# A change to a kernel

A Trainium2 kernel in Tile for eight cores. Each change is traced through the code before it is run; then its result is given, and at the end why.

## The inputs

From the reference program:

~~~python
D_MODEL = 1024
BATCH = 1
SEQ = 512
DEPTH = 1
CHUNK = 64
N_META = 16
META_PAD = CHUNK - N_META
Q_BLOCK = 128
FOX_HEADS = 8
FOX_HEAD_DIM = 64
FOX_WIDTH = FOX_HEADS * FOX_HEAD_DIM
GDN_HEADS = 8
GDN_HEAD_DIM = 64
GDN_WIDTH = GDN_HEADS * GDN_HEAD_DIM
GDN_CONV = 4
D_FF = 2816
FFN_CONV = 3
IN_SPLITS = (3 * FOX_WIDTH, FOX_HEADS, 3 * GDN_WIDTH, GDN_WIDTH, GDN_HEADS, GDN_HEADS, 2 * D_MODEL)
IN_WIDTH = 3 * FOX_WIDTH + FOX_HEADS + 4 * GDN_WIDTH + 2 * GDN_HEADS + 2 * D_MODEL
RMS_EPS = 1e-6
NEG_INF = -1e30
kernel_name = "hybrid_fox_gdn_convffn_meta"
_first_inputs = setup_float32
_narrow_inputs = setup_float32
~~~

The reference program's inputs, by name, type and shape, before any split over the cores:

~~~text
x: bfloat16 [1, 512, 1024]
meta_tokens: bfloat16 [16, 1024]
w_in: bfloat16 [1, 1024, 5656]
fgt_bias: bfloat16 [1, 8]
gdn_conv_w: bfloat16 [1, 4, 1536]
gdn_a_log: bfloat16 [1, 8]
gdn_dt_bias: bfloat16 [1, 8]
gdn_norm_w: bfloat16 [1, 64]
gate_bias: bfloat16 [1, 2048]
w_branch_fox: bfloat16 [1, 512, 1024]
w_branch_gdn: bfloat16 [1, 512, 1024]
w_out: bfloat16 [1, 1024, 1024]
norm_mix_w: bfloat16 [1, 1024]
norm_ffn_w: bfloat16 [1, 1024]
ffn_w_up: bfloat16 [1, 1024, 5632]
ffn_conv_w: bfloat16 [1, 3, 5632]
ffn_conv_b: bfloat16 [1, 5632]
ffn_w_down: bfloat16 [1, 2816, 1024]
norm_final_w: bfloat16 [1024]
~~~

## The kernel

This version passes the check below.

~~~python
import numpy as np
import ml_dtypes
from concourse import mybir
import concourse.bass as bass
BF = mybir.dt.bfloat16
F = mybir.dt.float32
AF = mybir.ActivationFunctionType
OP = mybir.AluOpType
GROUPS = [list(range(8))]
EPS = 1e-6
NEG = -1e30
P = 106
NB = 5
T = P * NB
HALF = [(0, 3), (3, 2)]
KA = 6
LEVELS = (2, 4, 8, 16, 32, 64)
def input_shard_spec():
    return {}
def _consts():
    i = np.arange(128)
    p, f = i[:, None], i[None, :]
    ident = (p == f).astype(np.float32)
    blocks = [np.where(f > p, NEG, 0.0),
              np.where(f < p, NEG, 0.0),
              -(((p % 2 == 0) & (f == p + 1)).astype(np.float32))]
    for b in LEVELS:
        m = (((p // b) % 2 == 1) & (f // b == p // b - 1)).astype(np.float32)
        blocks.append(-m.T)
    eye = np.zeros((128, 192))
    eye[:64, 64:128] = np.eye(64)
    blocks.append(eye)
    cb = np.concatenate(blocks, 1).astype(ml_dtypes.bfloat16)
    triu = (p <= f).astype(np.float32)
    stril = (p > f).astype(np.float32)
    pair = (p % 64 == f % 64).astype(np.float32)
    cf = np.concatenate([triu, stril, pair], 1).astype(ml_dtypes.bfloat16)
    return ident.astype(ml_dtypes.bfloat16), cb, cf
def kernel(tc, ins, outs, dbg=None):
    nc = tc.nc
    out = outs[0]
    V, S, G, PE, SP = nc.vector, nc.scalar, nc.gpsimd, nc.tensor, nc.sync
    ci_np, cb_np, cf_np = _consts()
    ci_d = nc.inline_tensor(ci_np, name="ci_tab")
    cb_d = nc.inline_tensor(cb_np, name="cb_tab")
    cf_d = nc.inline_tensor(cf_np, name="cf_tab")
    pid = SP.partition_id()
    with tc.sbuf_pool(name="sb", bufs=1) as sb, tc.sbuf_pool(name="wk", bufs=2) as wk, \
            tc.psum_pool(name="pp", bufs=6) as pp, tc.psum_pool(name="pq", bufs=1) as pq:
        def ps(shape, dt=F, name="ps"):
            return pp.tile(shape, dt, tag="ps", name=name)
        def mm(o, l, r, start=True, stop=True):
            PE.matmul(o, l, r, start=start, stop=stop, skip_group_check=True)
        x = ins["x"][0]
        meta = ins["meta_tokens"]
        w_in = ins["w_in"][0]
        identb_t = sb.tile([128, 128], BF, name="identb")
        cb = sb.tile([128, cb_np.shape[1]], BF, name="cb")
        cfb = sb.tile([128, 384], BF, name="cfb")
        identf_t = sb.tile([128, 128], F, name="identf")
        cf = sb.tile([128, 384], F, name="cf")
        S.dma_start(out=identb_t[:], in_=ci_d[:, :])
        junkA = sb.tile([128, 1024], BF, name="junkA")
        wz = sb.tile([128, 128], BF, name="wz")
        V.memset(wz[:], 0.0)
        xt = [sb.tile([P, 1024], BF, name=f"xt{b}") for b in range(NB)]
        V.memset(xt[4][96:P, :], 0.0)
        SP.dma_start(out=xt[0][0:16], in_=meta[:, :])
        SP.dma_start(out=xt[0][16:P], in_=x[0:90, :])
        for b in range(1, NB):
            n = min(P, 528 - b * P)
            SP.dma_start(out=xt[b][0:n], in_=x[b * P - 16:b * P - 16 + n, :])
        prowm = sb.tile([8, 128], BF, name="prowm")
        S.dma_start(out=prowm[:], in_=ins["norm_mix_w"][0].rearrange("(k p) -> k p", p=128))
        prow = sb.tile([32, 192], BF, name="prow")
        V.memset(prow[:], 0.0)
        def wload(name, cols):
            n = sum(c[1] for c in cols)
            t = sb.tile([128, 8, n], BF, name=name)
            o = 0
            for off, c in cols:
                SP.dma_start(out=t[:, :, o:o + c], in_=w_in[:, bass.ds(off, c)].rearrange("(k p) c -> p k c", p=128))
                o += c
            return t
        w_gqk = wload("w_gqk", [(pid * 64 + 1544, 64), (pid * 64 + 1544 + 512, 64)])
        w_nat = wload("w_nat", [(pid + 3592, 1), (pid + 3600, 1), (pid + 1536, 1), (pid * 64 + 3080, 64), (pid * 64 + 1024, 64)])
        hs = sb.tile([128, 4], BF, name="hs")
        V.memset(hs[:], 0.0)
        SP.dma_start(out=prow[0:4, :].rearrange("t (i c) -> t i c", i=3), in_=ins["gdn_conv_w"][0].rearrange("t (i c) -> t i c", i=3)[:, :, bass.ds(pid * 64, 64)])
        w_vq = wload("w_vq", [(pid * 64 + 1544 + 1024, 64), (pid * 64, 64)])
        SP.dma_start(out=hs[:, 2:3], in_=ins["gdn_dt_bias"][:, bass.ds(pid, 1)].partition_broadcast(128))
        SP.dma_start(out=hs[:, 3:4], in_=ins["gdn_a_log"][:, bass.ds(pid, 1)].partition_broadcast(128))
        SP.dma_start(out=hs[:, 0:1], in_=ins["fgt_bias"][:, bass.ds(pid, 1)].partition_broadcast(128))
        SP.dma_start(out=cfb[:], in_=cf_d[:, :])
        SP.dma_start(out=cb[:], in_=cb_d[:, :])
        w_fk = wload("w_fk", [(pid * 64 + 512, 64)])
        nw = sb.tile([128, 64], BF, name="nw")
        SP.dma_start(out=nw[:], in_=ins["gdn_norm_w"][0:1, :].partition_broadcast(128))
        xown = sb.tile([66, 1024], BF, name="xown")
        SP.dma_start(out=xown[0:64], in_=x[bass.ds(pid * 64, 64), :])
        SP.dma_start(out=xown[64:66], in_=meta[14:16, :])
        SP.dma_start(out=prow[8:16, 0:128], in_=ins["norm_ffn_w"][0].rearrange("(k p) -> k p", p=128))
        SP.dma_start(out=prow[16:32, 0:128], in_=ins["gate_bias"][0].rearrange("(k p) -> k p", p=128))
        w_gate = [sb.tile([128, 8, 1024], BF, name=f"w_gate{i}", tag=f"big{i}") for i in range(2)]
        for i in range(2):
            for k in range(0, 8, 2):
                SP.dma_start(out=w_gate[i][:, k:k + 2], in_=w_in[k * 128:(k + 2) * 128, 3608 + 1024 * i:4632 + 1024 * i].rearrange("(k p) c -> p k c", p=128))
        w_br = []
        for nm in ("w_branch_fox", "w_branch_gdn"):
            t = sb.tile([128, 4, 1024], BF, name=nm)
            SP.dma_start(out=t[:], in_=ins[nm][0].rearrange("(p e) c -> p e c", e=4))
            w_br.append(t)
        w_o = sb.tile([128, 8, 1024], BF, name="w_o")
        for k in range(0, 8, 2):
            SP.dma_start(out=w_o[:, k:k + 2], in_=ins["w_out"][0][k * 128:(k + 2) * 128].rearrange("(k p) c -> p k c", p=128))
        w_up = [sb.tile([128, 8, 352], BF, name=f"w_up{g}") for g in range(2)]
        for g in range(2):
            for k in range(0, 8, 4):
                SP.dma_start(out=w_up[g][:, k:k + 4], in_=ins["ffn_w_up"][0][k * 128:(k + 4) * 128, bass.ds(pid * 352 + g * 2816, 352)].rearrange("(k p) c -> p k c", p=128))
        KR = [128, 128, 96]
        prow2 = sb.tile([24, 128], BF, name="prow2")
        V.memset(prow2[:], 0.0)
        fw, fb = ins["ffn_conv_w"][0], ins["ffn_conv_b"]
        for g in range(2):
            for k in range(3):
                r0 = g * 12 + k * 4
                SP.dma_start(out=prow2[r0:r0 + 3, 0:KR[k]], in_=fw[:, bass.ds(pid * 352 + g * 2816 + k * 128, KR[k])])
                SP.dma_start(out=prow2[r0 + 3:r0 + 4, 0:KR[k]], in_=fb[:, bass.ds(pid * 352 + g * 2816 + k * 128, KR[k])])
        w_dn = sb.tile([128, 3, 1024], BF, name="w_dn")
        SP.dma_start(out=w_dn[:, 0:2], in_=ins["ffn_w_down"][0][bass.ds(pid * 352, 256), :].rearrange("(k p) c -> p k c", p=128))
        SP.dma_start(out=w_dn[0:96, 2], in_=ins["ffn_w_down"][0][bass.ds(pid * 352 + 256, 96), :])
        wfb = sb.tile([128, 512], BF, name="wfb")
        nf = ins["norm_final_w"].rearrange("(c n) -> c n", c=2)
        for ch in range(2):
            SP.dma_start(out=wfb[ch * 64:(ch + 1) * 64], in_=nf[ch:ch + 1, :].partition_broadcast(64))
        identb = identb_t[:]
        foxm = cb[:, 0:128]
        maskT = cb[:, 128:256]
        m1T = cb[:, 256:384]
        mT = [cb[:, 384 + 128 * i:512 + 128 * i] for i in range(6)]
        esel = cb[0:64, 1152:1344]
        V.tensor_copy(identf_t[:], identb)
        identf = identf_t[:]
        triu = cf[:, 0:128]
        stril = cf[:, 128:256]
        pairm = cf[:, 256:384]
        onesf = sb.tile([128, 128], F, name="onesf")
        V.memset(onesf[:], 1.0)
        onesb = sb.tile([128, 1], BF, name="onesb")
        V.memset(onesb[:], 1.0)
        nhalf = sb.tile([128, 8], F, name="nhalf")
        V.memset(nhalf[:], -0.5)
        phalf = sb.tile([128, 8], F, name="phalf")
        V.memset(phalf[:], 0.5)
        cst = sb.tile([128, 4], F, name="cst")
        V.memset(cst[:, 1:2], 1.0)
        junkV = sb.tile([128, 1024], BF, name="junkV")
        hTa = [sb.tile([128, KA, n * P], BF, name=f"hTa{h}") for h, (b0, n) in enumerate(HALF)]
        hTb = [sb.tile([128, 8 - KA, n * P], BF, name=f"hTb{h}") for h, (b0, n) in enumerate(HALF)]
        def hTk(h, k):
            return hTa[h][:, k] if k < KA else hTb[h][:, k - KA]
        ss = [sb.tile([P, n], F, name=f"ss{h}") for h, (b0, n) in enumerate(HALF)]
        rstd = [sb.tile([P, n], F, name=f"rstd{h}") for h, (b0, n) in enumerate(HALF)]
        rbc = [sb.tile([128, n * P], F, name=f"rbc{h}") for h, (b0, n) in enumerate(HALF)]
        mixw_t = sb.tile([128, 8], F, name="mixw")
        mixw = mixw_t[:]
        def mixload():
            ptm = ps([128, 8], BF, "ptm")
            PE.transpose(ptm[:], prowm[:], identb[0:8, 0:8])
            V.tensor_copy(mixw_t[:], ptm[:])
        def blk(h, j):
            b = HALF[h][0] + j
            p = ps([128, KA, P], BF, "xT")
            p2 = ps([128, 8 - KA, P], BF, "xT2")
            for k in range(8):
                PE.transpose(p[:, k] if k < KA else p2[:, k - KA], xt[b][:, k * 128:(k + 1) * 128], identb[0:P, 0:P])
            V.tensor_tensor(hTa[h][:, :, j * P:(j + 1) * P], p[:, 0:KA], mixw[:, 0:KA].unsqueeze(2).to_broadcast([128, KA, P]), OP.mult)
            for k in range(KA, 8):
                S.activation(hTb[h][:, k - KA, j * P:(j + 1) * P], p2[:, k - KA], AF.Copy, scale=mixw[:, k:k + 1])
        def sqs(h, j):
            b = HALF[h][0] + j
            acc = ss[h][:, j:j + 1]
            if b % 2 == 0:
                S.activation(junkA[0:P, :], xt[b][:], AF.Square, accum_out=acc)
            else:
                V.tensor_tensor_reduce(junkV[0:P, :], xt[b][:], xt[b][:], 1.0, 0.0, OP.mult, OP.add, acc)
        def stat(h):
            n = HALF[h][1]
            V.tensor_scalar(ss[h][:], ss[h][:], 1.0 / 1024, EPS, OP.mult, OP.add)
            G.tensor_tensor(rstd[h][:], ss[h][:], nhalf[0:P, 0:n], OP.pow)
        def rbcs(h):
            n = HALF[h][1]
            pr = ps([128, n * P], F, "pr")
            for j in range(n):
                mm(pr[:, j * P:(j + 1) * P], rstd[h][:, j:j + 1].to_broadcast([P, 128]), identf[0:P, 0:P])
            S.copy(rbc[h][:], pr[:])
        def proj(w, h, M, lo=0):
            n = HALF[h][1] * P
            p = ps([128, n], F, "proj")
            for k in range(8):
                mm(p[lo:lo + M], w[:, k, :], hTk(h, k), start=k == 0, stop=k == 7)
            return p
        uqk = [sb.tile([128, 3 + n * P], BF, name=f"uqk{h}") for h, (b0, n) in enumerate(HALF)]
        uvq = [sb.tile([128, 3 + n * P], BF, name=f"uvq{h}") for h, (b0, n) in enumerate(HALF)]
        V.memset(uqk[0][:, 0:3], 0.0)
        V.memset(uvq[0][:, 0:3], 0.0)
        def evac(u, h, p):
            n = HALF[h][1] * P
            V.tensor_tensor(u[h][:, 3:3 + n], p[:], rbc[h][:], OP.mult)
            if h == 0:
                V.tensor_copy(u[1][:, 0:3], u[0][:, 3 * P:3 * P + 3])
        nall = sb.tile([P, NB, 131], F, name="nall")
        znat = nall[:, :, 3:67]
        vnat = sb.tile([P, NB, 64], BF, name="vnat")
        fba = nall
        def nat(h):
            b0, n = HALF[h]
            for j in range(n):
                b = b0 + j
                p = ps([P, 131], F, "nat")
                for k in range(8):
                    mm(p[:], hTk(h, k)[:, j * P:(j + 1) * P], w_nat[:, k, :], start=k == 0, stop=k == 7)
                V.tensor_scalar(nall[:, b], p[:], rstd[h][:, j:j + 1], None, OP.mult)
            V.tensor_copy(vnat[:, b0:b0 + n], nall[:, b0:b0 + n, 67:131])
        hsf = sb.tile([128, 4], F, name="hsf")
        y = sb.tile([P, NB, 2], F, name="y")
        e1 = sb.tile([P, NB, 2], F, name="e1")
        A_ = sb.tile([128, 1], F, name="A_")
        beta = sb.tile([P, NB], F, name="beta")
        sp = sb.tile([P, NB, 2], F, name="sp")
        g = sb.tile([P, NB], F, name="g")
        spf = sb.tile([P, NB], F, name="spf")
        def soft():
            V.tensor_scalar(y[:, :, 0], fba[:, :, 2], hsf[0:P, 0:1], -1.0, OP.add, OP.mult)
            V.tensor_scalar(y[:, :, 1], fba[:, :, 1], hsf[0:P, 2:3], None, OP.add)
            S.activation(e1[:], y[:], AF.Abs)
            S.activation(e1[:], e1[:], AF.Exp, scale=-1.0)
            S.activation(A_[:], hsf[:, 3:4], AF.Exp)
            S.activation(beta[:], fba[:, :, 0], AF.Tanh, scale=0.5)
            S.activation(e1[:], e1[:], AF.Ln, bias=cst[0:P, 1:2])
        def soft1():
            V.scalar_tensor_tensor(sp[:], y[:], 0.0, e1[:], OP.max, OP.add)
            V.tensor_scalar(g[:], sp[:, :, 1], A_[0:P], -1.0, OP.mult, OP.mult)
            for h, (b0, n) in enumerate(HALF):
                V.tensor_tensor(gl_[h][:], stril[0:P, 0:P].unsqueeze(1).to_broadcast([P, n, P]),
                                g[:, b0:b0 + n].unsqueeze(2).to_broadcast([P, n, P]), OP.mult)
            G.tensor_scalar(beta[:], beta[:], 0.5, 0.5, OP.mult, OP.add)
            G.tensor_copy(spf[:], sp[:, :, 0])
        pgs = []
        def decay_mm():
            pg = ps([P, 2, NB], F, "pg")
            mm(pg[:, 0], triu[0:P, 0:P], g[:])
            mm(pg[:, 1], onesf[0:P, 0:P], g[:])
            pgs.append(pg)
        ge = sb.tile([P, 3, NB], F, name="ge")
        e = sb.tile([P, 3, NB], F, name="e")
        def decay():
            pg = pgs[0]
            V.tensor_copy(ge[:, 0], pg[:, 0])
            V.tensor_copy(ge[:, 2], pg[:, 1])
            V.tensor_tensor(ge[:, 1], ge[:, 2], ge[:, 0], OP.subtract)
            S.activation(e[:], ge[:], AF.Exp)
        DT = [sb.tile([P, n, P], F, name=f"DT{h}") for h, (b0, n) in enumerate(HALF)]
        gl_ = [sb.tile([P, n, P], F, name=f"gl{h}") for h, (b0, n) in enumerate(HALF)]
        def dts(h):
            b0, n = HALF[h]
            W = ps([P, n, P], F, "W")
            mm(W[:], identb[0:P, 0:P], maskT[0:P, 0:P].unsqueeze(1).to_broadcast([P, n, P]), True, False)
            for i in range(n):
                mm(W[:, i], gl_[h][:, i], triu[0:P, 0:P], False, i == n - 1)
            return lambda: S.activation(DT[h][:], W[:], AF.Exp)
        par = sb.tile([128, 8], F, name="par")
        cdq = [sb.tile([128, 128], BF, name=f"cdq{j}") for j in range(4)]
        cdv = [sb.tile([64, 64], BF, name=f"cdv{j}") for j in range(4)]
        def cwts():
            pt = ps([128, 2, 4], BF, "pt")
            PE.transpose(pt[:, 0], prow[0:4, 0:128], identb[0:4, 0:4])
            PE.transpose(pt[0:64, 1], prow[0:4, 128:192], identb[0:4, 0:4])
            V.tensor_copy(par[:, 0:4], pt[:, 0])
            V.tensor_copy(par[0:64, 4:8], pt[0:64, 1])
            for j in range(4):
                V.tensor_scalar(cdq[j][:], identb, par[:, j:j + 1], None, OP.mult)
            for j in range(4):
                S.activation(cdv[j][:], identb[0:64, 0:64], AF.Copy, scale=par[0:64, 4 + j:5 + j])
        kvT = [sb.tile([128, n * P], BF, name=f"kvT{h}") for h, (b0, n) in enumerate(HALF)]
        qT = [sb.tile([64, n * P], BF, name=f"qT{h}") for h, (b0, n) in enumerate(HALF)]
        sqk = [sb.tile([64, n * P], BF, name=f"sqk{h}") for h, (b0, n) in enumerate(HALF)]
        sqq = [sb.tile([64, n * P], BF, name=f"sqq{h}") for h, (b0, n) in enumerate(HALF)]
        def conv(h, kv):
            n = HALF[h][1] * P
            if kv:
                p = ps([128, n], F, "conv")
                for j in range(4):
                    mm(p[0:64], cdq[j][:, 64:128], uqk[h][:, j:j + n], j == 0, j == 3)
                for j in range(4):
                    mm(p[64:128], cdv[j][:], uvq[h][0:64, j:j + n], j == 0, j == 3)
                d, M = kvT[h], 128
            else:
                p = ps([64, n], F, "convq")
                for j in range(4):
                    mm(p[:], cdq[j][:, 0:64], uqk[h][:, j:j + n], j == 0, j == 3)
                d, M = qT[h], 64
            th = wk.tile([128, 3 * P], F, name="th")
            def fin_():
                S.activation(th[0:M, 0:n], p[:], AF.Tanh, scale=0.5)
                V.scalar_tensor_tensor(d[:], th[0:M, 0:n], 1.0, p[:], OP.add, OP.mult)
                if kv:
                    V.tensor_tensor(sqk[h][:], d[0:64], d[0:64], OP.mult)
                else:
                    S.activation(sqq[h][:], d[0:64], AF.Square)
            return fin_
        zs = sb.tile([P, NB, 64], F, name="zs")
        nwf = sb.tile([128, 64], F, name="nwf")
        dd = [dict(), dict()]
        def gdn(h):
            b0, n = HALF[h]
            r = dd[h]
            def t_(shape, dt, name):
                return sb.tile(shape, dt, name=f"{name}_{h}")
            def ck(t, i):
                return t[:, i * P:(i + 1) * P]
            def bcm(m):
                return m[0:P, 0:P].unsqueeze(1).to_broadcast([P, n, P])
            css = ps([P, 2, 4], F, "css")
            for i in range(n):
                mm(css[:, 0, i:i + 1], ck(sqk[h], i), onesb[0:64, :])
            KK = ps([P, n, P], F, "KK")
            for i in range(n):
                kk = ck(kvT[h], i)[0:64]
                mm(KK[:, i], kk, kk)
            c = t_([P, n], F, "c")
            kn = t_([P, n], F, "kn")
            V.tensor_scalar(kn[:], css[:, 0, 0:n], 4e-6, None, OP.add)
            V.reciprocal(c[:], kn[:])
            V.tensor_tensor(c[:], c[:], beta[:, b0:b0 + n], OP.mult)
            yield
            NT = t_([P, n, P], BF, "NT")
            for i in range(n):
                V.scalar_tensor_tensor(NT[:, i], KK[:, i], c[:, i:i + 1], DT[h][:, i], OP.mult, OP.mult)
            pn = ps([P, n, 128], BF, "pn")
            for i in range(n):
                PE.transpose(pn[:, i], ck(kvT[h], i), identb)
            U = wk.tile([P, n, P], BF, name=f"U{h}")
            V.tensor_tensor(U[:], NT[:], bcm(m1T), OP.mult)
            V.tensor_tensor(U[:], U[:], bcm(identb), OP.add)
            NmT = []
            for li in range(6):
                t = t_([P, n, P], BF, f"NmT{li}")
                (V if li < 2 else G).tensor_tensor(t[:], NT[:], bcm(mT[li]), OP.mult)
                NmT.append(t)
            G.tensor_tensor(kn[:], kn[:], phalf[0:P, 0:n], OP.pow)
            yield
            pT0 = ps([P, n, P], BF, "pT0")
            for i in range(n):
                PE.transpose(pT0[:, i], U[:, i], identb[0:P, 0:P])
            Tt = wk.tile([P, n, P], BF, name=f"T{h}")
            S.copy(Tt[:], pT0[:])
            yield
            kvn = t_([P, n, 128], BF, "kvn")
            S.copy(kvn[:], pn[:])
            for li in range(6):
                pX = ps([P, n, P], F, "pX")
                for i in range(n):
                    mm(pX[:, i], NmT[li][:, i], Tt[:, i])
                X = wk.tile([P, n, P], BF, name=f"X{h}")
                if h == 0:
                    V.tensor_copy(X[:], pX[:])
                else:
                    S.copy(X[:], pX[:])
                yield
                last = li == 5
                pU = ps([P, n, P], F, "pU")
                for i in range(n):
                    mm(pU[:, i], X[:, i], U[:, i])
                if not last:
                    pT = ps([P, n, P], F, "pT")
                    mm(pT[:], identb[0:P, 0:P], Tt[:], True, False)
                    for i in range(n):
                        mm(pT[:, i], U[:, i], X[:, i], False, i == n - 1)
                    Tt = wk.tile([P, n, P], BF, name=f"T{h}")
                    S.copy(Tt[:], pT[:])
                Un = wk.tile([P, n, P], BF, name=f"U{h}")
                V.tensor_tensor(Un[:], pU[:], U[:], OP.add)
                U = Un
                if li == 0:
                    rhs = t_([P, n, 128], BF, "rhs")
                    kt = t_([P, n, 64], BF, "kt")
                    ce = t_([P, 3, n], F, "ce")
                    V.tensor_scalar(ce[:, 0], kn[:], 0.5, None, OP.mult)
                    V.tensor_scalar(ce[:, 1], e[:, 0, b0:b0 + n], -1.0, None, OP.mult)
                    V.tensor_tensor(ce[:, 2], c[:], e[:, 1, b0:b0 + n], OP.mult)
                    def bce(i):
                        return ce[:, i].unsqueeze(2).to_broadcast([P, n, 64])
                    G.tensor_tensor(rhs[:, :, 0:64], kvn[:, :, 64:128], bce(0), OP.mult)
                    G.tensor_tensor(rhs[:, :, 64:128], kvn[:, :, 0:64], bce(1), OP.mult)
                    G.tensor_tensor(kt[:], kvn[:, :, 0:64], bce(2), OP.mult)
                if li == 3:
                    KQ = ps([P, n, P], F, "KQ")
                    for i in range(n):
                        mm(KQ[:, i], ck(kvT[h], i)[0:64], ck(qT[h], i))
                    AT = t_([P, n, P], BF, "AT")
                    for i in range(n):
                        V.scalar_tensor_tensor(AT[:, i], KQ[:, i], c[:, i:i + 1], DT[h][:, i], OP.mult, OP.mult)
                if li == 4:
                    css = ps([P, 4], F, "cssq")
                    for i in range(n):
                        mm(css[:, i:i + 1], ck(sqq[h], i), onesb[0:64, :])
                    qe = t_([P, n], F, "qe")
                    V.tensor_scalar(qe[:], css[:, 0:n], 64e-6, 64 * 4e-12, OP.mult, OP.add)
                yield
            pv = ps([P, n, 128], F, "pv")
            for i in range(n):
                mm(pv[:, i], U[:, i], rhs[:, i])
            pk = ps([64, n, P], F, "pk")
            for i in range(n):
                mm(pk[:, i], rhs[:, i, 64:128], U[:, i])
            vk = t_([P, n, 128], BF, "vk")
            S.copy(vk[:], pv[:])
            kcd = t_([64, n, P], BF, "kcd")
            V.tensor_copy(kcd[:], pk[:])
            yield
            pB = ps([64, n, 64], F, "pB")
            for i in range(n):
                mm(pB[:, i], kt[:, i], vk[:, i, 0:64])
            pM = ps([64, n, 64], F, "pM")
            for i in range(n):
                mm(pM[:, i], vk[:, i, 64:128], kt[:, i])
            Bs = t_([64, n, 64], F, "Bs")
            S.copy(Bs[:], pB[:])
            MT = t_([64, n, 64], BF, "MT")
            for i in range(n):
                V.scalar_tensor_tensor(MT[:, i], identf[0:64, 0:64], e[0:64, 2, b0 + i:b0 + i + 1], pM[:, i], OP.mult, OP.add)
            r.update(U=U, rhs=rhs, AT=AT, qe=qe, Bs=Bs, kcd=kcd, MT=MT)
            yield
        onf = sb.tile([P, NB, 64], BF, name="onf")
        fk = sb.tile([128, T], BF, name="fk")
        nc8 = sb.tile([P, T], F, name="nc8")
        def slots(dst, src):
            pot = ps([64, T], BF, "pot")
            for b in range(NB):
                PE.transpose(pot[:, b * P:(b + 1) * P], src[:, b], identb[0:P, 0:P])
            V.tensor_copy(dst[:, :, 0:64], pot[:, 16:528].rearrange("p (s t) -> p s t", s=8))
            V.tensor_copy(dst[:, :, 64:66], pot[:, 14:16].unsqueeze(1).to_broadcast([64, 8, 2]))
        def a2a(dst, src):
            with tc.collective(replica_groups=GROUPS, shared_outs=[dst[:]], sems=1) as cc:
                inc = cc.remote_dma_broadcast_einops(dst[:], src[:], remote_sem=cc.sems[0], rearrange="R (d e) S f -> S (R d) e f", sizes={"e": 4})
                cc.wait_inc(cc.sems[0], inc, acquire=[dst[:]])
        osl = [sb.tile([64, 8, 66], BF, name=f"osl{i}") for i in range(2)]
        orc = [sb.tile([128, 4, 66], BF, name=f"orc{i}") for i in range(2)]
        def fox():
            for h, (b0, n) in enumerate(HALF):
                p = proj(w_fk, h, 64, 64)
                V.tensor_tensor(fk[64:128, b0 * P:(b0 + n) * P], p[64:128], rbc[h][64:128], OP.mult)
                yield
            pre = sb.tile([P, NB], F, name="pre")
            V.memset(pre[:, 0:1], 0.0)
            for b in range(4):
                V.tensor_tensor(pre[:, b + 1:b + 2], pre[:, b:b + 1], spf[:, b:b + 1], OP.add)
            for h, (b0, n) in enumerate(HALF):
                pc = ps([P, n, P], F, "pc")
                for i in range(n):
                    mm(pc[:, i], spf[:, b0 + i:b0 + i + 1].to_broadcast([P, P]), triu[0:P, 0:P], True, False)
                    mm(pc[:, i], pre[:, b0 + i:b0 + i + 1].to_broadcast([P, P]), onesf[0:P, 0:P], False, True)
                S.activation(nc8[:, b0 * P:(b0 + n) * P], pc[:].rearrange("p n t -> p (n t)"), AF.Copy, scale=8.0)
                yield
            for b in range(NB):
                h = 0 if b < 3 else 1
                j = b - HALF[h][0]
                nk = (b + 1) * P
                w = 265 if nk > 512 else nk
                nb_ = 2 if nk > 512 else 1
                lq = uvq[h][64:128, 3 + j * P:3 + (j + 1) * P]
                sp_ = pq.tile([128, 2, 512], F, name="S_", tag="S_")
                for bb in range(nb_):
                    mm(sp_[0:P, bb, 0:w], lq, fk[64:128, bb * w:(bb + 1) * w], True, False)
                d0 = b * P - (nb_ - 1) * w
                mm(sp_[0:P, nb_ - 1, d0:d0 + P], identb[0:P, 0:P], foxm[0:P, 0:P], False, True)
                s2 = wk.tile([P, T], F, name="s2")
                mx = wk.tile([P, 1], F, name="mx")
                V.tensor_tensor_reduce(s2[:, 0:nk].rearrange("p (b w) -> p b w", b=nb_), sp_[0:P, 0:nb_, 0:w],
                                       nc8[:, 0:nk].rearrange("p (b w) -> p b w", b=nb_), 0.125, -3e38, OP.add, OP.max, mx[:])
                V.tensor_scalar(mx[:], mx[:], -1.0, None, OP.mult)
                yield
                pb = wk.tile([P, T], BF, name="pb")
                lsum = wk.tile([P, 1], F, name="lsum")
                S.activation(pb[:, 0:nk], s2[:, 0:nk], AF.Exp, bias=mx[:], accum_out=lsum[:])
                yield
                V.reciprocal(lsum[:], lsum[:])
                pP = ps([P, NB, P], BF, "pP")
                for jj in range(b + 1):
                    PE.transpose(pP[:, jj], pb[:, jj * P:(jj + 1) * P], identb[0:P, 0:P])
                PT = wk.tile([P, NB, P], BF, name="PT")
                S.copy(PT[:, 0:b + 1], pP[:, 0:b + 1])
                yield
                pO = ps([P, 64], F, "pO")
                for jj in range(b + 1):
                    mm(pO[:], PT[:, jj], vnat[:, jj], jj == 0, jj == b)
                S.activation(onf[:, b], pO[:], AF.Copy, scale=lsum[:])
                yield
            slots(osl[0], onf)
            a2a(orc[0], osl[0])
            yield
        def foxy():
            for q in range(2):
                py = ps([128, 4, 66], F, "pyf")
                for k in range(4):
                    for ee in range(4):
                        mm(py[:, k], w_br[0][:, ee, (q * 4 + k) * 128:(q * 4 + k + 1) * 128], orc[0][:, ee], ee == 0, ee == 3)
                V.scalar_tensor_tensor(mf[q][:], gth[0][:, q * 4:q * 4 + 4], 1.0, py[:], OP.add, OP.mult)
                yield
        mf = [sb.tile([128, 4, 66], F, name=f"mf{q}") for q in range(2)]
        gth = [sb.tile([128, 8, 66], F, name=f"gth{gi}") for gi in range(2)]
        parl = sb.tile([128, 32], F, name="parl")
        ffnw = parl[:, 8:16]
        def gates():
            so_ = sb.tile([66, 1], F, name="sown")
            S.activation(junkA[0:66, :], xown[:], AF.Square, accum_out=so_[:])
            V.tensor_scalar(so_[:], so_[:], 1.0 / 1024, EPS, OP.mult, OP.add)
            G.tensor_tensor(so_[:], so_[:], nhalf[0:66, 0:1], OP.pow)
            V.tensor_scalar(nwf[:], nw[:], 0.5, None, OP.mult)
            zt = sb.tile([P, NB, 64], F, name="zt", tag="junkV")
            S.activation(zt[:], znat, AF.Tanh, scale=0.5)
            V.scalar_tensor_tensor(zs[:], zt[:], 1.0, znat, OP.add, OP.mult)
            G.tensor_tensor(zs[:], zs[:], nwf[0:P].unsqueeze(1).to_broadcast([P, NB, 64]), OP.mult)
            yield
            ptl = ps([128, 32], BF, "ptl")
            PE.transpose(ptl[:], prow[:, 0:128], identb[0:32, 0:32])
            V.tensor_copy(parl[:], ptl[:])
            xnf = sb.tile([66, 1024], F, name="xnf")
            V.tensor_scalar(xnf[:], xown[:], so_[:], None, OP.mult)
            gb = sb.tile([128, 16], F, name="gb")
            V.tensor_scalar(gb[:], parl[:, 16:32], 0.5, None, OP.mult)
            yield
            hTo = sb.tile([128, 8, 66], BF, name="hTo")
            for q in range(2):
                p = ps([128, 4, 66], F, "xoT")
                for k in range(4):
                    PE.transpose(p[:, k], xnf[:, (q * 4 + k) * 128:(q * 4 + k + 1) * 128], identf[0:66, 0:66])
                V.tensor_tensor(hTo[:, q * 4:q * 4 + 4], p[:], mixw[:, q * 4:q * 4 + 4].unsqueeze(2).to_broadcast([128, 4, 66]), OP.mult)
                yield
            for q in range(4):
                p = ps([128, 4, 66], F, "pgt")
                for k4 in range(4):
                    cc_ = q * 4 + k4
                    for k in range(8):
                        mm(p[:, k4], w_gate[cc_ // 8][:, k, (cc_ % 8) * 128:(cc_ % 8 + 1) * 128], hTo[:, k], k == 0, k == 7)
                    if k4 % 2 == 1:
                        yield
                for k4 in range(4):
                    cc_ = q * 4 + k4
                    S.activation(gth[cc_ // 8][:, cc_ % 8], p[:, k4], AF.Tanh, scale=0.5, bias=gb[:, cc_:cc_ + 1])
                yield
        def chain(*gs):
            for g_ in gs:
                yield from g_
        fx = fox()
        ga = gdn(0)
        gb_ = gdn(1)
        gt = chain(gates(), foxy())
        live = [(ga, 1), (fx, 1), (gb_, 1), (fx, 1)]
        done = set()
        def step(s):
            if id(s) in done:
                return
            try:
                next(s)
            except StopIteration:
                done.add(id(s))
        ET = mybir.EngineType
        with tc.manual_schedule(engines={ET.PE, ET.Activation, ET.DVE, ET.Pool}):
            pw_ = pq.tile([128, 2, 512], F, name="pw_", tag="S_")
            def warm(c):
                for i in range(c):
                    mm(pw_[:, 0, :].rearrange("p (a b) -> p a b", a=4), wz[:], wz[:].unsqueeze(1).to_broadcast([128, 4, 128]), True, True)
            warm(7)
            mixload()
            blk(0, 0)
            sqs(0, 0)
            sqs(0, 1)
            blk(0, 1)
            warm(1)
            blk(0, 2)
            sqs(0, 2)
            warm(1)
            blk(1, 0)
            blk(1, 1)
            stat(0)
            sqs(1, 0)
            sqs(1, 1)
            stat(1)
            G.tensor_copy(cf[:], cfb[:])
            G.tensor_copy(hsf[:], hs[:])
            pa0 = proj(w_gqk, 0, 128)
            rbcs(0)
            pa1 = proj(w_gqk, 1, 128)
            evac(uqk, 0, pa0)
            rbcs(1)
            nat(0)
            evac(uqk, 1, pa1)
            nat(1)
            soft()
            cwts()
            pa0 = proj(w_vq, 0, 128)
            evac(uvq, 0, pa0)
            pa1 = proj(w_vq, 1, 128)
            evac(uvq, 1, pa1)
            f0 = conv(0, True)
            f1 = conv(1, True)
            soft1()
            f0()
            decay_mm()
            f1()
            f2 = conv(0, False)
            d0 = dts(0)
            step(ga)
            d0()
            f2()
            f3 = conv(1, False)
            d1 = dts(1)
            step(gb_)
            d1()
            decay()
            f3()
            step(ga)
            step(gb_)
        tc.no_sync_barrier()
        rnd = 0
        while id(ga) not in done or id(gb_) not in done:
            for s, _ in live:
                if s is fx:
                    with tc.high_priority(-100000):
                        step(s)
                else:
                    step(s)
            if rnd >= 4:
                with tc.high_priority(-200000):
                    step(gt)
            rnd += 1
        with tc.high_priority(-200000):
            for _ in range(9):
                step(gt)
        S0 = sb.tile([64, NB, 64], BF, name="Sst")
        V.tensor_copy(S0[:, 1], dd[0]["Bs"][:, 0])
        for i in range(1, 4):
            r = dd[0 if i < 3 else 1]
            ii = i if i < 3 else i - 3
            pS = ps([64, 64], F, "pS")
            mm(pS[:], r["MT"][:, ii], S0[:, i])
            V.tensor_tensor(S0[:, i + 1], pS[:], r["Bs"][:, ii], OP.add)
            step(fx)
        og = sb.tile([P, NB, 64], BF, name="og")
        for h, (b0, n) in enumerate(HALF):
            r = dd[h]
            pvn = ps([P, n, 64], F, "pvn")
            for i in range(n):
                b = b0 + i
                mm(pvn[:, i], r["U"][:, i], r["rhs"][:, i, 0:64], True, b == 0)
                if b:
                    mm(pvn[:, i], r["kcd"][:, i], S0[:, b], False, True)
            vn = sb.tile([P, n, 64], BF, name=f"vn{h}")
            S.copy(vn[:], pvn[:])
            r["vn"] = vn
        step(fx)
        for h, (b0, n) in enumerate(HALF):
            r = dd[h]
            po1 = ps([P, n, 64], F, "po1")
            po2 = ps([P, n, 64], F, "po2")
            for i in range(n):
                b = b0 + i
                if b:
                    mm(po1[:, i], qT[h][:, i * P:(i + 1) * P], S0[:, b])
            for i in range(n):
                mm(po2[:, i], r["AT"][:, i], r["vn"][:, i])
            qs = sb.tile([P, n, 64], F, name=f"qs{h}")
            o_ = sb.tile([P, n, 64], F, name=f"o_{h}")
            for i in range(n):
                b = b0 + i
                if b:
                    S.activation(qs[:, i], po1[:, i], AF.Copy, scale=e[:, 0, b:b + 1])
                else:
                    V.memset(qs[:, i], 0.0)
            V.tensor_tensor(o_[:], po2[:], qs[:], OP.add)
            so = sb.tile([P, n], F, name=f"so{h}")
            for i in range(n):
                S.activation(junkA[0:P, 0:64], o_[:, i], AF.Square, accum_out=so[:, i:i + 1])
            V.scalar_tensor_tensor(so[:], so[:], 1.0 / 64, r["qe"][:], OP.mult, OP.add)
            G.tensor_tensor(so[:], so[:], nhalf[0:P, 0:n], OP.pow)
            V.tensor_tensor(o_[:], o_[:], zs[:, b0:b0 + n], OP.mult)
            V.tensor_tensor(og[:, b0:b0 + n], o_[:], so[:].unsqueeze(2).to_broadcast([P, n, 64]), OP.mult)
            step(fx)
        for _ in range(60):
            step(fx)
        for _ in range(60):
            step(gt)
        slots(osl[1], og)
        a2a(orc[1], osl[1])
        mr = [sb.tile([128, 4, 66], BF, name=f"mr{q}") for q in range(2)]
        for q in range(2):
            py = ps([128, 4, 66], F, "pyg")
            for k in range(4):
                for ee in range(4):
                    mm(py[:, k], w_br[1][:, ee, (q * 4 + k) * 128:(q * 4 + k + 1) * 128], orc[1][:, ee], ee == 0, ee == 3)
            mg = sb.tile([128, 4, 66], F, name=f"mg{q}")
            V.scalar_tensor_tensor(mg[:], gth[1][:, q * 4:q * 4 + 4], 1.0, py[:], OP.add, OP.mult)
            V.tensor_tensor(mr[q][:], mg[:], mf[q][:], OP.add)
        h1 = sb.tile([66, 1024], F, name="h1", tag="xnf")
        for c in range(2):
            p = ps([66, 512], F, "pw")
            for k in range(8):
                mm(p[:], mr[k // 4][:, k % 4], w_o[:, k, c * 512:(c + 1) * 512], k == 0, k == 7)
            V.scalar_tensor_tensor(h1[:, c * 512:(c + 1) * 512], p[:], 0.5, xown[:, c * 512:(c + 1) * 512], OP.mult, OP.add)
        s1 = sb.tile([66, 2], F, name="s1")
        S.activation(junkA[0:66, 0:512], h1[:, 0:512], AF.Square, accum_out=s1[:, 0:1])
        S.activation(junkA[0:66, 512:1024], h1[:, 512:1024], AF.Square, accum_out=s1[:, 1:2])
        r1 = sb.tile([66, 1], F, name="r1")
        V.tensor_tensor(r1[:], s1[:, 0:1], s1[:, 1:2], OP.add)
        V.tensor_scalar(r1[:], r1[:], 1.0 / 1024, EPS, OP.mult, OP.add)
        r2 = sb.tile([66, 1], F, name="r2")
        G.tensor_tensor(r2[:], r1[:], nhalf[0:66, 0:1], OP.pow)
        h2 = sb.tile([66, 1024], BF, name="h2", tag="xt2")
        V.tensor_scalar(h2[:], h1[:], r2[:], None, OP.mult)
        ph = ps([128, 8, 66], BF, "ph")
        for k in range(8):
            PE.transpose(ph[:, k], h2[:, k * 128:(k + 1) * 128], identb[0:66, 0:66])
        h2s = sb.tile([128, 8, 66], BF, name="h2s")
        V.tensor_tensor(h2s[:], ph[:], ffnw.unsqueeze(2).to_broadcast([128, 8, 66]), OP.mult)
        h2f = sb.tile([128, 8, 514], BF, name="h2f", tag="big0")
        V.tensor_copy(h2f[:, :, 0:2], h2s[:, :, 64:66])
        with tc.collective(replica_groups=GROUPS, shared_outs=[h2f[:]], sems=1) as cc:
            inc = cc.remote_dma_broadcast_einops(h2f[:, :, 2:514], h2s[:, :, 0:64], remote_sem=cc.sems[0], repeat="R p k f -> S p k (R f)")
            cc.wait_inc(cc.sems[0], inc, acquire=[h2f[:]])
        h1h = sb.tile([64, 1024], BF, name="h1h", tag="xt0")
        h1l = sb.tile([64, 1024], BF, name="h1l", tag="xt1")
        S.copy(h1h[:], h1[0:64])
        V.tensor_tensor(h1l[:], h1[0:64], h1h[:], OP.subtract)
        pt2 = ps([128, 32], BF, "pt2")
        PE.transpose(pt2[:, 0:24], prow2[:], identb[0:24, 0:24])
        par2 = sb.tile([128, 24], F, name="par2")
        V.tensor_copy(par2[:], pt2[:, 0:24])
        actT = [sb.tile([128, 512], BF, name=f"actT{k}") for k in range(3)]
        for k in range(3):
            R_ = KR[k]
            for hf in range(2):
                cv = []
                for gi in range(2):
                    p = ps([R_, 258], F, "pu")
                    for kk in range(8):
                        mm(p[:], w_up[gi][:, kk, k * 128:k * 128 + R_], h2f[:, kk, hf * 256:hf * 256 + 258], kk == 0, kk == 7)
                    pc0 = gi * 12 + k * 4
                    a0 = wk.tile([128, 256], F, name=f"a0{gi}", tag=("s2","a01")[gi])
                    S.activation(a0[0:R_], p[:, 2:258], AF.Identity, scale=par2[0:R_, pc0 + 2:pc0 + 3], bias=par2[0:R_, pc0 + 3:pc0 + 4])
                    V.scalar_tensor_tensor(a0[0:R_], p[:, 1:257], par2[0:R_, pc0 + 1:pc0 + 2], a0[0:R_], OP.mult, OP.add)
                    V.scalar_tensor_tensor(a0[0:R_], p[:, 0:256], par2[0:R_, pc0:pc0 + 1], a0[0:R_], OP.mult, OP.add)
                    cv.append(a0)
                th = wk.tile([128, 256], F, name="thf", tag="th")
                S.activation(th[0:R_], cv[0][0:R_], AF.Tanh, scale=0.5)
                V.scalar_tensor_tensor(th[0:R_], th[0:R_], 1.0, cv[0][0:R_], OP.add, OP.mult)
                G.tensor_tensor(actT[k][0:R_, hf * 256:(hf + 1) * 256], th[0:R_], cv[1][0:R_], OP.mult)
        rec = sb.tile([128, 8, 512], BF, name="rec", tag="big1")
        for ch in range(2):
            part = sb.tile([128, 4, 512], BF, name=f"part{ch}", tag=("w_branch_fox","w_branch_gdn")[ch])
            for b in range(4):
                p = ps([128, 512], F, "pd")
                for k in range(3):
                    l = actT[k][0:KR[k], b::4]
                    mm(p[:], l, w_dn[0:KR[k], k, ch * 512:(ch + 1) * 512], k == 0, k == 2)
                if b % 2 == 0:
                    S.activation(part[:, b], p[:], AF.Copy, scale=0.5)
                else:
                    V.tensor_scalar(part[:, b], p[:], 0.5, None, OP.mult)
            with tc.collective(replica_groups=GROUPS, shared_outs=[rec[ch * 64:(ch + 1) * 64]], sems=1) as cc:
                inc = cc.remote_dma_broadcast_einops(rec[ch * 64:(ch + 1) * 64], part[:], remote_sem=cc.sems[0], rearrange="R (S i) b c -> S (i b) R c")
                cc.wait_inc(cc.sems[0], inc, acquire=[rec[ch * 64:(ch + 1) * 64]])
        tot = ps([128, 512], F, "tot")
        for ch in range(2):
            sel = esel[:, 64 - 64 * ch:192 - 64 * ch]
            mm(tot[:], sel, h1h[:, ch * 512:(ch + 1) * 512], ch == 0, False)
            mm(tot[:], sel, h1l[:, ch * 512:(ch + 1) * 512], False, False)
        for r in range(8):
            mm(tot[:], identb, rec[:, r], False, r == 7)
        sf = sb.tile([128, 1], F, name="sf")
        S.activation(junkA[:, 0:512], tot[:], AF.Square, accum_out=sf[:])
        pf2 = ps([128, 1], F, "pf2")
        mm(pf2[:], pairm, sf[:])
        rf = sb.tile([128, 1], F, name="rf")
        V.tensor_scalar(rf[:], pf2[:], 1.0 / 1024, EPS, OP.mult, OP.add)
        rf2 = sb.tile([128, 1], F, name="rf2")
        G.tensor_tensor(rf2[:], rf[:], nhalf[:, 0:1], OP.pow)
        fin = sb.tile([128, 512], BF, name="fin")
        V.scalar_tensor_tensor(fin[:], tot[:], rf2[:], wfb[:], OP.mult, OP.mult)
        ev = sb.tile([128, 8, 512], BF, name="ev", tag="big0")
        with tc.collective(replica_groups=GROUPS, shared_outs=[ev[:]], sems=1) as cc:
            inc = cc.remote_dma_broadcast_einops(ev[:], fin[:], remote_sem=cc.sems[0], repeat="R p f -> S p R f")
            cc.wait_inc(cc.sems[0], inc, acquire=[ev[:]])
        for ch in range(2):
            SP.dma_start(out=out[0].rearrange("(r t) (c n) -> c t r n", t=64, c=2)[ch], in_=ev[ch * 64:(ch + 1) * 64])
        if dbg is not None:
            dbg(locals())
~~~

## The check

Each version is built for the chip and then run in the instruction-level simulator with its race detector on. The run must end, and the outputs must be finite and agree with the reference within bounds. A version can fail by a data race, a semaphore race, a deadlock, NaN or inf, wrong values, a read of memory that it has not written, or a refusal by the build. The simulator fills memory that was never written with NaN and refuses most reads of bytes that still belong to an earlier tile. Tile gives a tile its slot at its first write; tiles of one tag take their slots in the order in which the code first writes them, while other ready work may be reordered; a deadlock over slots is found when the kernel is built.

## Change 1, to the kernel above

~~~diff
--- before.py
+++ after.py
@@ -467,23 +467,24 @@
                 h = 0 if b < 3 else 1
                 j = b - HALF[h][0]
                 nk = (b + 1) * P
-                w = 265 if nk > 512 else nk
-                nb_ = 2 if nk > 512 else 1
                 lq = uvq[h][64:128, 3 + j * P:3 + (j + 1) * P]
-                sp_ = pq.tile([128, 2, 512], F, name="S_", tag="S_")
-                for bb in range(nb_):
-                    mm(sp_[0:P, bb, 0:w], lq, fk[64:128, bb * w:(bb + 1) * w], True, False)
-                d0 = b * P - (nb_ - 1) * w
-                mm(sp_[0:P, nb_ - 1, d0:d0 + P], identb[0:P, 0:P], foxm[0:P, 0:P], False, True)
+                pieces = [(0, nk)] if nk <= 512 else [(0, 4 * P), (4 * P, P)]
                 s2 = wk.tile([P, T], F, name="s2")
-                mx = wk.tile([P, 1], F, name="mx")
-                V.tensor_tensor_reduce(s2[:, 0:nk].rearrange("p (b w) -> p b w", b=nb_), sp_[0:P, 0:nb_, 0:w],
-                                       nc8[:, 0:nk].rearrange("p (b w) -> p b w", b=nb_), 0.125, -3e38, OP.add, OP.max, mx[:])
-                V.tensor_scalar(mx[:], mx[:], -1.0, None, OP.mult)
+                mx = wk.tile([P, 2], F, name="mx")
+                for pi, (k0, w) in enumerate(pieces):
+                    sp_ = pq.tile([128, 512], F, name="S_", tag="S_") if pi == 0 else ps([128, 512], F, "S_2")
+                    dg = k0 + w == nk
+                    mm(sp_[0:P, 0:w], lq, fk[64:128, k0:k0 + w], True, not dg)
+                    if dg:
+                        mm(sp_[0:P, w - P:w], identb[0:P, 0:P], foxm[0:P, 0:P], False, True)
+                    V.tensor_tensor_reduce(s2[:, k0:k0 + w], sp_[0:P, 0:w], nc8[:, k0:k0 + w], 0.125, -3e38, OP.add, OP.max, mx[:, pi:pi + 1])
+                if len(pieces) > 1:
+                    V.tensor_tensor(mx[:, 0:1], mx[:, 0:1], mx[:, 1:2], OP.max)
+                V.tensor_scalar(mx[:, 0:1], mx[:, 0:1], -1.0, None, OP.mult)
                 yield
                 pb = wk.tile([P, T], BF, name="pb")
                 lsum = wk.tile([P, 1], F, name="lsum")
-                S.activation(pb[:, 0:nk], s2[:, 0:nk], AF.Exp, bias=mx[:], accum_out=lsum[:])
+                S.activation(pb[:, 0:nk], s2[:, 0:nk], AF.Exp, bias=mx[:, 0:1], accum_out=lsum[:])
                 yield
                 V.reciprocal(lsum[:], lsum[:])
                 pP = ps([P, NB, P], BF, "pP")
@@ -568,10 +569,10 @@
                 done.add(id(s))
         ET = mybir.EngineType
         with tc.manual_schedule(engines={ET.PE, ET.Activation, ET.DVE, ET.Pool}):
-            pw_ = pq.tile([128, 2, 512], F, name="pw_", tag="S_")
+            pw_ = pq.tile([128, 512], F, name="pw_", tag="pw_")
             def warm(c):
                 for i in range(c):
-                    mm(pw_[:, 0, :].rearrange("p (a b) -> p a b", a=4), wz[:], wz[:].unsqueeze(1).to_broadcast([128, 4, 128]), True, True)
+                    mm(pw_[:].rearrange("p (a b) -> p a b", a=4), wz[:], wz[:].unsqueeze(1).to_broadcast([128, 4, 128]), True, True)
             warm(7)
             mixload()
             blk(0, 0)
@@ -611,88 +612,86 @@
             decay_mm()
             f1()
             f2 = conv(0, False)
+            warm(2)
             d0 = dts(0)
             step(ga)
             d0()
             f2()
+            warm(2)
             f3 = conv(1, False)
             d1 = dts(1)
+            warm(1)
             step(gb_)
             d1()
             decay()
             f3()
+            warm(2)
+            step(fx)
             step(ga)
             step(gb_)
-        tc.no_sync_barrier()
-        rnd = 0
-        while id(ga) not in done or id(gb_) not in done:
-            for s, _ in live:
-                if s is fx:
-                    with tc.high_priority(-100000):
-                        step(s)
-                else:
-                    step(s)
-            if rnd >= 4:
-                with tc.high_priority(-200000):
+            step(fx)
+            rnd = 0
+            while id(ga) not in done or id(gb_) not in done:
+                step(ga)
+                step(gb_)
+                step(fx)
+                warm(1)
+                step(fx)
+                if rnd >= 4:
                     step(gt)
-            rnd += 1
-        with tc.high_priority(-200000):
-            for _ in range(9):
+                rnd += 1
+            S0 = sb.tile([64, NB, 64], BF, name="Sst")
+            V.tensor_copy(S0[:, 1], dd[0]["Bs"][:, 0])
+            for i in range(1, 4):
+                r = dd[0 if i < 3 else 1]
+                ii = i if i < 3 else i - 3
+                pS = ps([64, 64], F, "pS")
+                mm(pS[:], r["MT"][:, ii], S0[:, i])
+                V.tensor_tensor(S0[:, i + 1], pS[:], r["Bs"][:, ii], OP.add)
+                step(fx)
+            og = sb.tile([P, NB, 64], BF, name="og")
+            for h, (b0, n) in enumerate(HALF):
+                r = dd[h]
+                pvn = ps([P, n, 64], F, "pvn")
+                for i in range(n):
+                    b = b0 + i
+                    mm(pvn[:, i], r["U"][:, i], r["rhs"][:, i, 0:64], True, b == 0)
+                    if b:
+                        mm(pvn[:, i], r["kcd"][:, i], S0[:, b], False, True)
+                vn = sb.tile([P, n, 64], BF, name=f"vn{h}")
+                S.copy(vn[:], pvn[:])
+                r["vn"] = vn
+            step(fx)
+            for h, (b0, n) in enumerate(HALF):
+                r = dd[h]
+                po1 = ps([P, n, 64], F, "po1")
+                po2 = ps([P, n, 64], F, "po2")
+                for i in range(n):
+                    b = b0 + i
+                    if b:
+                        mm(po1[:, i], qT[h][:, i * P:(i + 1) * P], S0[:, b])
+                for i in range(n):
+                    mm(po2[:, i], r["AT"][:, i], r["vn"][:, i])
+                qs = sb.tile([P, n, 64], F, name=f"qs{h}")
+                o_ = sb.tile([P, n, 64], F, name=f"o_{h}")
+                for i in range(n):
+                    b = b0 + i
+                    if b:
+                        S.activation(qs[:, i], po1[:, i], AF.Copy, scale=e[:, 0, b:b + 1])
+                    else:
+                        V.memset(qs[:, i], 0.0)
+                V.tensor_tensor(o_[:], po2[:], qs[:], OP.add)
+                so = sb.tile([P, n], F, name=f"so{h}")
+                for i in range(n):
+                    S.activation(junkA[0:P, 0:64], o_[:, i], AF.Square, accum_out=so[:, i:i + 1])
+                V.scalar_tensor_tensor(so[:], so[:], 1.0 / 64, r["qe"][:], OP.mult, OP.add)
+                G.tensor_tensor(so[:], so[:], nhalf[0:P, 0:n], OP.pow)
+                V.tensor_tensor(o_[:], o_[:], zs[:, b0:b0 + n], OP.mult)
+                V.tensor_tensor(og[:, b0:b0 + n], o_[:], so[:].unsqueeze(2).to_broadcast([P, n, 64]), OP.mult)
+                step(fx)
+            for _ in range(60):
                 step(gt)
-        S0 = sb.tile([64, NB, 64], BF, name="Sst")
-        V.tensor_copy(S0[:, 1], dd[0]["Bs"][:, 0])
-        for i in range(1, 4):
-            r = dd[0 if i < 3 else 1]
-            ii = i if i < 3 else i - 3
-            pS = ps([64, 64], F, "pS")
-            mm(pS[:], r["MT"][:, ii], S0[:, i])
-            V.tensor_tensor(S0[:, i + 1], pS[:], r["Bs"][:, ii], OP.add)
-            step(fx)
-        og = sb.tile([P, NB, 64], BF, name="og")
-        for h, (b0, n) in enumerate(HALF):
-            r = dd[h]
-            pvn = ps([P, n, 64], F, "pvn")
-            for i in range(n):
-                b = b0 + i
-                mm(pvn[:, i], r["U"][:, i], r["rhs"][:, i, 0:64], True, b == 0)
-                if b:
-                    mm(pvn[:, i], r["kcd"][:, i], S0[:, b], False, True)
-            vn = sb.tile([P, n, 64], BF, name=f"vn{h}")
-            S.copy(vn[:], pvn[:])
-            r["vn"] = vn
-        step(fx)
-        for h, (b0, n) in enumerate(HALF):
-            r = dd[h]
-            po1 = ps([P, n, 64], F, "po1")
-            po2 = ps([P, n, 64], F, "po2")
-            for i in range(n):
-                b = b0 + i
-                if b:
-                    mm(po1[:, i], qT[h][:, i * P:(i + 1) * P], S0[:, b])
-            for i in range(n):
-                mm(po2[:, i], r["AT"][:, i], r["vn"][:, i])
-            qs = sb.tile([P, n, 64], F, name=f"qs{h}")
-            o_ = sb.tile([P, n, 64], F, name=f"o_{h}")
-            for i in range(n):
-                b = b0 + i
-                if b:
-                    S.activation(qs[:, i], po1[:, i], AF.Copy, scale=e[:, 0, b:b + 1])
-                else:
-                    V.memset(qs[:, i], 0.0)
-            V.tensor_tensor(o_[:], po2[:], qs[:], OP.add)
-            so = sb.tile([P, n], F, name=f"so{h}")
-            for i in range(n):
-                S.activation(junkA[0:P, 0:64], o_[:, i], AF.Square, accum_out=so[:, i:i + 1])
-            V.scalar_tensor_tensor(so[:], so[:], 1.0 / 64, r["qe"][:], OP.mult, OP.add)
-            G.tensor_tensor(so[:], so[:], nhalf[0:P, 0:n], OP.pow)
-            V.tensor_tensor(o_[:], o_[:], zs[:, b0:b0 + n], OP.mult)
-            V.tensor_tensor(og[:, b0:b0 + n], o_[:], so[:].unsqueeze(2).to_broadcast([P, n, 64]), OP.mult)
-            step(fx)
-        for _ in range(60):
-            step(fx)
-        for _ in range(60):
-            step(gt)
-        slots(osl[1], og)
+            slots(osl[1], og)
         a2a(orc[1], osl[1])
         mr = [sb.tile([128, 4, 66], BF, name=f"mr{q}") for q in range(2)]
         for q in range(2):
~~~

### Trace

1. The hunks, in order.
   - Hunk 1, `fox()`: the score tile shrinks from `[128, 2, 512]` to `[128, 512]` on tag `S_`. Block 4 is split as (0, 424) and (424, 106), with the second piece in a `ps` tile. `mx` grows to `[P, 2]`, and the Exp bias becomes `mx[:, 0:1]`.
   - Hunk 2: `pw_` becomes one bank on its own tag `pw_`.
   - Hunk 3: `warm` calls are added, two `step(fx)` calls move into the prelude, and `no_sync_barrier` and the priorities go. The round loop, the S0 recurrence, the output part and `slots(osl[1], og)` move into `manual_schedule`. The two 9- and 60-trip drains become one 60-trip drain of `gt`, and the 60-trip drain of `fx` is removed.

2. PSUM space. `pp` has 6 slots of one bank. `pq` held one two-bank tag; it now holds `S_` (512 × 4 = 2048 B) and `pw_` (2048 B), so the total is still 8 banks. `pw_` is only written, always by PE with `True, True`, so extra `warm` calls add no cross-engine access to that bank.

3. The split scores. For b=0, nk=106: one piece, w=106, `dg` true, and the mask goes to columns 0:106. For b=3, nk=424: one piece, mask at 318:424. For b=4, nk=530: piece 0 is (0, 424) with `dg` false, so its matmul is `True, True`. Piece 1 is (424, 106) with `dg` true and mask at 0:106 of its own bank, which is global 424:530. Each matmul output is at most 424 fp32, under a bank. Each group opens with `start=True` in its own bank, so no bits of another open group are cleared.

4. The reduction over pieces. Each call reads `sp_` (PSUM) and `nc8` (SBUF), so only one tensor input is from PSUM, as the Trainium skill's PSUM page demands of VectorE. Is `mx[:, 1:2]` read unwritten when there is one piece? No: the combining line sits under `if len(pieces) > 1`, and the bias reads only column 0. For b=4 both columns are written first. `s2[:, 0:530]` is covered by 0:424 and 424:530. The maximum over two pieces equals the former maximum.

5. Does `fox` still finish without its 60-trip drain? Its yields are 2 (projection) + 2 (`pc`) + 5 × 4 + 1 = 25, so step 25 runs `slots` and `a2a`. `gdn` yields 3 + 6 × 2 + 1 + 1 = 17, and step 18 ends it. Two steps precede the loop, so the loop runs 16 rounds. `fx` gets 2 + 32 = 34 steps in total before S0; step 25 falls in round 11. It finishes.

6. Does `gt` reach `foxy` after `orc[0]` exists, and does it finish? `gates` yields 2 + 2 + 4 × 3 = 16, and rounds 4 to 15 give 12 steps. The remaining steps, including `foxy`'s two yields, fall in the 60-trip drain, after `a2a(orc[0], ...)`. `mf` is therefore written before `mr` reads it.

7. PSUM slots under a fixed engine order: can a first write need a slot whose last reader comes later in the code? At `dts(1)` the live tiles are `pg` (read in `decay`), `KK` of half 0, `convq` of half 1 and `W` of half 1. `step(gb_)` adds `css` and `KK`, making exactly 6. The added `warm` calls there take no `ps` slot, and no `step(fx)` is placed before `d1()`, `decay()` and `f3()`, which free three; `css` was read inside the step. So at the new `step(fx)` only two `KK` tiles live.

8. Onward, first trips. `fx` step 1 takes `proj` and evacuates it in the same step. `ga` step 2 frees its `KK` before `pn` is written; `gb_` likewise. Two `pn` tiles live when `fx` step 2 runs. In round 0 `pT0` is transient and both `pc` tiles are copied within their steps. Round 1 copies `pn` before `pX`. A middle round holds at most `pU` and `pT`, plus `pgt`, the only tile kept across yields from then on. Block 4's `S_2` is read in its own step. The last rounds use `pv`, `pk`, then `pB`, `pM`. The count stays under 6.

9. The `S_` tag has one slot: block b+1's first write follows block b's `tensor_tensor_reduce` in code order. The `wk` tags (two slots) are used serially: `U` and `Un` overlap by two, and `s2`, `pb`, `PT` by at most two. Code order is thus a complete serial order for the listed engines.

10. Moved reads. `fx` step 1 needs `w_fk`, `hTa`/`hTb` and `rbc`, all written before it in code. Step 3 reads `spf`, written in `soft1()`. Block 0 reads `uvq`, `nc8` and `fk`, and `vnat` comes from `nat`. The S0 loop reads `Bs`, `MT` and `kcd` from `r.update` in step 17, done before the loop ends. `S0[:, 0]` and the `po1` part for b=0 stay unwritten and unread.

11. The removed barrier. Was it ordering data? Producers and consumers touch the same tiles, whose accesses give Tile its dependencies. Later `ps` tiles such as `pyg` and `pt2` take slots in code order. `zt` on tag `junkV` follows the `sqs` uses.

12. A collective now sits inside `manual_schedule`. Could its wait hold an engine in a cycle? After round 11 the ops that depend on `orc[0]` are `foxy`'s; the data it sends, `osl[0]`, is complete before it, and all eight cores run the same order. If Pool takes the wait, no operand of the send needs a later Pool op: `onf` uses PE, ACT and DVE. Whether the builder accepts a collective there is not in the printed lines.

13. SP is outside the listed engines. The weight loads it issues take first-use slots, so PE's wait on `w_gate` in round 5 or later is met.

14. Weighing: no shape, slot or order fault was found. The riskiest new access is the `S_2` tile beside interleaved `gdn` tiles, closed by its read in the same step; the residual doubt is the collective under the manual schedule. A pass is expected.

Verdict before the run: it passes the check (chance of passing: 80 in 100).

### Result

The version passed the check.

## Why change 1 passed

A near version deadlocked:

~~~text
concourse.bass_interp.DeadlockException: Deadlock detected!
Tile S__709 (needed by I-710, InstMatmult from kernel.py::53) is waiting for a slot of tag 'S_' (without tag= or offset=, a tile's tag is its name) of pool 'pq' (bufs=1); all of that tag's slots are held by pw__285.
If the tiles on a line above must be live at the same time, raise bufs= for their tag or give some of them another tag.
Core 0, ins I-711, InstMatmult from kernel.py::53 deadlocked waiting for instruction I-710, InstMatmult from kernel.py::53 to start in instruction I-711
[cut]
~~~

From that version to this one:

~~~diff
--- before.py
+++ after.py
@@ -468,21 +468,22 @@
                 j = b - HALF[h][0]
                 nk = (b + 1) * P
-                w = 265 if nk > 512 else nk
-                nb_ = 2 if nk > 512 else 1
                 lq = uvq[h][64:128, 3 + j * P:3 + (j + 1) * P]
-                sp_ = pq.tile([128, 2, 512], F, name="S_", tag="S_")
-                for bb in range(nb_):
-                    mm(sp_[0:P, bb, 0:w], lq, fk[64:128, bb * w:(bb + 1) * w], True, False)
-                d0 = b * P - (nb_ - 1) * w
-                mm(sp_[0:P, nb_ - 1, d0:d0 + P], identb[0:P, 0:P], foxm[0:P, 0:P], False, True)
+                pieces = [(0, nk)] if nk <= 512 else [(0, 4 * P), (4 * P, P)]
                 s2 = wk.tile([P, T], F, name="s2")
-                mx = wk.tile([P, 1], F, name="mx")
-                V.tensor_tensor_reduce(s2[:, 0:nk].rearrange("p (b w) -> p b w", b=nb_), sp_[0:P, 0:nb_, 0:w],
-                                       nc8[:, 0:nk].rearrange("p (b w) -> p b w", b=nb_), 0.125, -3e38, OP.add, OP.max, mx[:])
-                V.tensor_scalar(mx[:], mx[:], -1.0, None, OP.mult)
+                mx = wk.tile([P, 2], F, name="mx")
+                for pi, (k0, w) in enumerate(pieces):
+                    sp_ = pq.tile([128, 512], F, name="S_", tag="S_") if pi == 0 else ps([128, 512], F, "S_2")
+                    dg = k0 + w == nk
+                    mm(sp_[0:P, 0:w], lq, fk[64:128, k0:k0 + w], True, not dg)
+                    if dg:
+                        mm(sp_[0:P, w - P:w], identb[0:P, 0:P], foxm[0:P, 0:P], False, True)
+                    V.tensor_tensor_reduce(s2[:, k0:k0 + w], sp_[0:P, 0:w], nc8[:, k0:k0 + w], 0.125, -3e38, OP.add, OP.max, mx[:, pi:pi + 1])
+                if len(pieces) > 1:
+                    V.tensor_tensor(mx[:, 0:1], mx[:, 0:1], mx[:, 1:2], OP.max)
+                V.tensor_scalar(mx[:, 0:1], mx[:, 0:1], -1.0, None, OP.mult)
                 yield
                 pb = wk.tile([P, T], BF, name="pb")
                 lsum = wk.tile([P, 1], F, name="lsum")
-                S.activation(pb[:, 0:nk], s2[:, 0:nk], AF.Exp, bias=mx[:], accum_out=lsum[:])
+                S.activation(pb[:, 0:nk], s2[:, 0:nk], AF.Exp, bias=mx[:, 0:1], accum_out=lsum[:])
                 yield
                 V.reciprocal(lsum[:], lsum[:])
@@ -569,8 +570,8 @@
         ET = mybir.EngineType
         with tc.manual_schedule(engines={ET.PE, ET.Activation, ET.DVE, ET.Pool}):
-            pw_ = pq.tile([128, 2, 512], F, name="pw_", tag="S_")
+            pw_ = pq.tile([128, 512], F, name="pw_", tag="pw_")
             def warm(c):
                 for i in range(c):
-                    mm(pw_[:, 0, :].rearrange("p (a b) -> p a b", a=4), wz[:], wz[:].unsqueeze(1).to_broadcast([128, 4, 128]), True, True)
+                    mm(pw_[:].rearrange("p (a b) -> p a b", a=4), wz[:], wz[:].unsqueeze(1).to_broadcast([128, 4, 128]), True, True)
             warm(7)
             mixload()
~~~

The place most likely to break is the bank shared by the warm-up matmuls and the scores. Under `manual_schedule` the PE order is the code order, and `warm(1)` now runs in every round, between two `step(fx)` calls. So `pw_` stays live until the last `warm`. `fox` first writes `S_` in its fifth step, the first `step(fx)` of round 1, and that round's `warm(1)` and all later ones follow.

The near version kept `pw_` as `tag="S_"` in `pq` with `bufs=1`. The message says `S__709`, needed by I-710, waits for a slot "held by pw__285". Its release needs later warm matmuls, which sit behind I-710 on PE: a cycle. I-711 (likely the mask matmul) waits for I-710.

The line that prevents this is `pw_ = pq.tile([128, 512], F, name="pw_", tag="pw_")`. It fits only because `S_` shrank too: 6 + 1 + 1 = 8 banks, where a two-bank `S_` plus a one-bank `pw_` would need 9. The `pieces` split makes the one-bank `S_` sufficient. The rule comes from the message and Tile's slot rule.

In the kernel before the change the shared tag was safe: its last `warm(1)` preceded `stat(0)`, and every `step(fx)` came after the manual block.

On a chip. No chip run of this version is shown, and a pass in the simulator leaves that open.

The trace in hindsight. The forecast was right. Steps 2 and 9 come nearest: the separate tag and the `S_` order. Neither asks what the interleaved `warm(1)` would do on a shared slot, so the main risk closes only by side effect, and step 14 names `S_2` instead.

False: step 10, "The S0 loop reads `Bs`, `MT` and `kcd`". That loop reads `MT` and `Bs`; `kcd` is read by the later `pvn` matmuls. It is written in time either way.

The other counts hold on recount: 25 `fox` yields, 17 `gdn` yields, 16 rounds, round 11, the peak of 6 tiles and 8 banks.

Step 12 rested on a guess about Pool taking the wait: here, on `cc.sems[0]` and without `block_collective=True`, `cc.wait_inc` itself executes nothing. The result settles its doubt whether the builder accepts a collective there.

To carry over. When a fixed engine order interleaves a long-lived scratch tile's writes with another tile's first write, check that the two do not share a one-slot tag, and recount PSUM banks once the tags are split.
